# A change to a kernel

A Trainium2 kernel in raw Bass. Each change is traced through the code before it is run; then its result is given, and at the end why.

## The inputs

From the reference program:

~~~python
D_MODEL = 1024
BATCH = 1
SEQ = 512
DEPTH = 1
N_HEADS = 8
HEAD_DIM = 64
ATTN_WIDTH = N_HEADS * HEAD_DIM
KV_LATENT = 128
IDX_HEADS = 4
IDX_DIM = 32
TOPK_MAX = 256
Q_BLOCK = 128
ATTN_SCALE = HEAD_DIM ** -0.5
IDX_W_SCALE = (IDX_HEADS ** -0.5) * (IDX_DIM ** -0.5)
POOL_WINDOWS = (2, 4, 8, 16)
POOL_GROUPS = 4
POOL_GROUP_DIM = 128
POOL_WIDTH = POOL_GROUPS * POOL_GROUP_DIM
N_EXPERTS = 32
TOP_K = 4
D_FF = D_MODEL // 2
MOE_BLOCK = 512
SWIGLU_LIMIT = 7.0
SWIGLU_ALPHA = 1.702
RMS_EPS = 1e-6
COL_WIDTHS = (ATTN_WIDTH, KV_LATENT, IDX_HEADS * IDX_DIM, IDX_DIM, IDX_HEADS, POOL_WIDTH, D_MODEL, D_MODEL)
IN_WIDTH = sum(COL_WIDTHS)
SPLIT_OFFSETS = tuple(int(v) for v in np.cumsum(COL_WIDTHS)[:-1])
kernel_name = 'hybrid_dsa_pool_moe_adaln'
_drawn_inputs = setup_inputs
def setup_inputs(seed: int = 0) -> dict:
    key = jax.random.key(seed)
    ks = jax.random.split(key, 24)
    f32 = jnp.float32
    nrm = lambda k, shp, s: jax.random.normal(k, shp, f32) * s
    D = D_MODEL
    return {
        'x': nrm(ks[0], (BATCH, SEQ, D), 1.0),
        'c': nrm(ks[1], (BATCH, D), 1.0),
        'norm1_g': 1.0 + nrm(ks[2], (DEPTH, D), 0.05),
        'norm2_g': 1.0 + nrm(ks[3], (DEPTH, D), 0.05),
        'w_ada': nrm(ks[4], (DEPTH, D, 6 * D), 0.5 * D ** -0.5),
        'b_ada': nrm(ks[5], (DEPTH, 6 * D), 0.02),
        'w_in': nrm(ks[6], (DEPTH, D, IN_WIDTH), D ** -0.5),
        'kv_norm_g': 1.0 + nrm(ks[7], (DEPTH, KV_LATENT), 0.05),
        'w_uk': nrm(ks[8], (DEPTH, KV_LATENT, N_HEADS, HEAD_DIM), HEAD_DIM ** -0.5),
        'w_uv': nrm(ks[9], (DEPTH, KV_LATENT, N_HEADS, HEAD_DIM), KV_LATENT ** -0.5),
        'w_pool': nrm(ks[10], (DEPTH, POOL_GROUPS, POOL_GROUP_DIM, POOL_GROUP_DIM), POOL_GROUP_DIM ** -0.5),
        'pool_scale': 1.0 + nrm(ks[11], (DEPTH, POOL_WIDTH), 0.1),
        'w_a_up': nrm(ks[12], (DEPTH, ATTN_WIDTH, D), ATTN_WIDTH ** -0.5),
        'w_b_up': nrm(ks[13], (DEPTH, POOL_WIDTH, D), POOL_WIDTH ** -0.5),
        'w_out': nrm(ks[14], (DEPTH, D, D), D ** -0.5),
        'w_router': nrm(ks[15], (DEPTH, D, N_EXPERTS), D ** -0.5),
        'b_router': nrm(ks[16], (DEPTH, N_EXPERTS), 0.01),
        'w_gu': nrm(ks[17], (DEPTH, N_EXPERTS, D, 2 * D_FF), D ** -0.5),
        'b_gu': nrm(ks[18], (DEPTH, N_EXPERTS, 2 * D_FF), 0.02),
        'w_down': nrm(ks[19], (DEPTH, N_EXPERTS, D_FF, D), D_FF ** -0.5),
        'b_down': nrm(ks[20], (DEPTH, N_EXPERTS, D), 0.02),
        'final_g': 1.0 + nrm(ks[21], (D,), 0.05),
    }
def setup_inputs(seed=0):
    import zlib
    import numpy as np
    out = dict(_drawn_inputs(seed))
    spreads = {}
    factors = {'norm1_g': 2.991,
     'kv_norm_g': 4.879,
     'b_router': 11.006,
     'b_gu': 8.0,
     'b_down': 23.288,
     'norm2_g': 2.769}
    for name, (base, spread) in spreads.items():
        noise = np.random.default_rng([zlib.crc32(name.encode()), seed]).standard_normal(out[name].shape)
        drawn = base * np.exp(spread * noise) if base else spread * noise
        out[name] = __import__('jax').numpy.asarray(drawn.astype(out[name].dtype))
    for name, factor in factors.items():
        out[name] = (out[name] * factor).astype(out[name].dtype)
    return out
~~~

## The kernel

This version passes the check below. Parts that the changes do not touch are left out, as marked.

~~~python
import math
from contextlib import ExitStack
import concourse.bass as bass
from concourse import mybir
from concourse.alu_op_type import AluOpType as ALU
F32 = mybir.dt.float32
BF16 = mybir.dt.bfloat16
F32R = mybir.dt.float32r
U32 = mybir.dt.uint32
ACT = mybir.ActivationFunctionType
AX = mybir.AxisListType
P = 128
T, D = 512, 1024
C = T // P
KD = D // P
H, HD = 8, 64
# ... lines 17 to 23 left out
NE, TOPK, DFF = 32, 4, 512
KF = DFF // P
LIMIT, ALPHA, EPS = 7.0, 1.702, 1e-6
# ... lines 27 to 36 left out
HIDDEN = -1e30
NOWHERE = 4096.0
# ... lines 39 to 48 stand in the diff
          slots=SLOTS):
    ctx = ExitStack()
    with ctx:
        def sb(name, shape, dt=F32):
            return ctx.enter_context(nc.sbuf_tensor(name, shape, dt))
        def sem(name):
            return ctx.enter_context(nc.semaphore(name))
# ... lines 56 to 59 left out
        mix = sb("mix", [P, 4096])
        attn = sb("attn", [P, 5184])
        small = sb("small", [P, 2048])
# ... lines 63 to 67 left out
        maskb = sb("maskb", [P, 1280])
        icnt = sb("icnt", [P, PG, PAD])
        ident = sb("ident", [P, P])
# ... lines 71 to 95 left out
        cmax = sb("cmax", [P, 1])
# ... lines 97 to 102 stand in the diff
        parts = ExitStack()
        h_hi = parts.enter_context(nc.sbuf_tensor("h_hi", [P, KD, T], F32R))
        wb_hl = parts.enter_context(nc.sbuf_tensor("wb_hl", [P, 2, 2, KD, P], F32R))
        zo_hl = parts.enter_context(nc.sbuf_tensor("zo_hl", [P, 2, PG, T], F32R))
        parts.enter_context(nc.sbuf_tensor("parts_gap", [P, 4096], F32))
        h_lo = parts.enter_context(nc.sbuf_tensor("h_lo", [P, KD, T], F32R))
        parts.close()
# ... lines 110 to 124 stand in the diff
        qT = area_b[:, 2048:4096].rearrange("p (g t) -> p g t", g=PG)
        dT = qT
        h2 = area_a[:, :].rearrange("p (c d) -> p c d", c=C)
# ... lines 128 to 137 left out
        g2b = attn[:, 3072:4096]
# ... lines 139 to 156 left out
        first = natural[:, 0:C * slots].rearrange("p (c s) -> p c s", c=C)
# ... lines 158 to 160 left out
        OHE = 4
        LATE_GROUPS = {1: (2,), 2: (3,), 3: (4, 5), 4: (6, 7)}
# ... lines 163 to 165 left out
        b3 = maskb[0:3 * NE, 0:512].bitcast(BF16)
        braw = T3[0:3 * NE, 0:2, :].rearrange("p a t -> p (a t)")
        bres = uvp[0:3 * NE, :, :].rearrange("p a t -> p (a t)")
# ... lines 169 to 178 stand in the diff
        fgb = late[:, 2:4, :].rearrange("p a t -> p (a t)")
        def ada_piece(j):
            return w_ada[0, :, j * CH:(j + 1) * CH].rearrange("(p k) n -> p k n", k=KD)
        def in_piece(at, width):
            return w_in[0, :, at:at + width].rearrange("(k p) n -> p k n", p=P)
        PIECES = ([("a", j, ada_piece(j)) for j in range(4)]
# ... lines 185 to 194 left out
        FR = 4
        slot_of = [0, 1, 2, 3, 0, 1] + [2, 0, 1] + [2, 0, 2] + [1, 2, 1] + [2, 2] + [0] + [2, 1] + [0] + [2, 1]
        before = [None if n < FR else max(m for m in range(n) if slot_of[m] == slot_of[n])
                  for n in range(len(PIECES))]
        NFP = len(PIECES)
# ... lines 200 to 209 left out
        JOBS = ([("sv", 0, "D")]
# ... lines 211 to 252 left out
        number = {(k, i): n for n, (k, i, _) in enumerate(JOBS)}
        emptied = [sum(1 for j in JOBS[:n + 1] if j[2] == JOBS[n][2]) for n in range(len(JOBS))]
        def bank(kind, i=0):
# ... lines 256 to 265 left out
        job_done = sem("job_done")
# ... lines 267 to 271 left out
        h2_out, wt_out, y_begun = sem("h2_out"), sem("wt_out"), sem("y_begun")
# ... lines 273 to 285 left out
        up_ok, prod_ok = sem("up_ok"), sem("prod_ok")
        mask_ok, oh_ok, oh_used, idx_ok = sem("mask_ok"), sem("oh_ok"), sem("oh_used"), sem("idx_ok")
# ... lines 288 to 303 stand in the diff
        ov_tx, ov_xt, ov_gu, ov_gt, ov_th, ov_av = (sem("ov_" + n) for n in
                                                    ("tx", "xt", "gu", "gt", "th", "av"))
        ov_ta, ov_at, ov_dn, ov_y, ov_add = (sem("ov_" + n) for n in ("ta", "at", "dn", "y", "add"))
        ov_rk, ov_i1, ov_up, ov_wc = (sem("ov_" + n) for n in ("rk", "i1", "up", "wc"))
# ... lines 308 to 315 left out
        def spread(row, n=D):
            return row.rearrange("(o n) -> o n", o=1).broadcast_to([P, n])
        def up_source(e, q):
# ... lines 319 to 349 stand in the diff
        BLOCKS = [(kind, m) for kind, count in (("q", 4), ("pool", PG), ("gb", KD), ("ga", KD)) for m in range(count)]
# ... lines 351 to 361 left out
        def buffer_free(eng, kb):
            if turn_no[kb] >= 2:
# ... lines 364 to 366 left out
                else:
                    eng.wait_ge(job_done, number[kind, m] + 1)
        def up_w_block(kind, m):
            return piece("wb" if kind == "B" else "wa")[:, :, m * P:(m + 1) * P]
        def block_w(n):
# ... lines 372 to 378 stand in the diff
            sp.dma_start(cnd[:, 0, :], c[0, :].rearrange("(p k) -> p k", k=KD)).then_inc(c_in, 16)
            sp.dma_start(X[:, :, :], rows(x[0])).then_inc(x_in, 16)
            sp.dma_start(sv[0:16, :], b_ada[0, 0:2 * D].rearrange("(r n) -> r n", n=P)).then_inc(sv_in, 16)
            sp.dma_start(sv[16:24, :], norm1_g[0].rearrange("(r n) -> r n", n=P)).then_inc(sv_in, 16)
            sp.dma_start(sv[24:28, :], pool_scale[0].rearrange("(r n) -> r n", n=P)).then_inc(sv_in, 16)
            def used(n):
                kind, i, _ = PIECES[n]
# ... lines 386 to 393 left out
            for n, (kind, i, src) in enumerate(PIECES):
                if n >= FR:
                    used(before[n])
                sp.dma_start(piece(kind, i), src).then_inc(piece_in[slot_of[n]], 16)
                if n == 3:
                    sp.dma_start(kvgb[:, :], spread(kv_norm_g[0], LAT)).then_inc(kvg_in, 16)
                if n == 5:
                    sp.dma_start(wr[:, :, :], w_router[0].rearrange("(p k) n -> p k n", k=KD)).then_inc(wr_in, 16)
                    sp.dma_start(br[:, :], b_router[0].rearrange("(e o) -> e o", o=1)).then_inc(wr_in, 16)
# ... lines 403 to 465 stand in the diff
            for ch in range(C):
                sp.wait_ge(res_ok, ch + 1)
                sp.dma_start(rows(out[0])[:, ch, :], res[:, ch, :]).then_inc(out_done, 16)
            sp.wait_ge(out_done, 16 * C)
        @block.gpsimd
        def _(pool):
# ... lines 472 to 644 left out
        def _(act):
# ... lines 646 to 739 left out
            for g in range(NGR):
# ... lines 741 to 760 left out
                if g == 0:
                    for i in range(PG):
                        nc.scalar.activation(zT[:, i, :], job("z", i), ACT.Copy,
                                             scale=svT[:, 24 + i:25 + i]).then_inc(by_act, 1)
# ... lines 765 to 774 left out
            act.wait_ge(job_done, number["B", KD - 1] + 1)
# ... lines 776 to 778 left out
            for m in range(KD):
                src = job("ga", m)
                if m >= 2:
                    act.wait_ge(by_vec, emptied[number["A", m - 2]])
# ... lines 783 to 801 stand in the diff
                buffer_free(act, ("merged", k))
                nc.scalar.activation(merged_part(k, 0), mT[:, k, :], ACT.Copy)
                nc.scalar.activation(w_out_part(k, 0), piece("wo", 0)[:, k, :], ACT.Copy).then_inc(o_hi_ok, 1)
            def h2T_copy(ch):
                for half in range(2):
                    nc.scalar.activation(h2T[:, 4 * half:4 * half + 4, ch * P:(ch + 1) * P],
                                         job("h2T", 2 * ch + half).rearrange("p (k t) -> p k t", k=4),
                                         ACT.Copy).then_inc(by_act, 1)
# ... lines 810 to 824 left out
            logits(C - 1)
# ... lines 826 to 892 stand in the diff
            for ch in range(C):
                act.wait_ge(x2_ok, ch + 1)
                link(nc.scalar.activation(res[:, ch, :], Yin[:, ch, :], ACT.Square, accum_out=ss4[:, ch:ch + 1]))
# ... lines 896 to 898 left out
        def _(dve):
# ... lines 900 to 980 left out
                v.tensor_tensor(row, job("row", j)[32 * r:32 * r + 1, :], row, ALU.add).then_inc(by_vec, 1)
# ... lines 982 to 1051 left out
            for m in range(KD):
# ... lines 1053 to 1059 left out
                dve.wait_ge(by_act, emptied[number["ga", m]])
# ... lines 1061 to 1064 left out
                    up_low("A", m + 1)
            for k in range(1, KD):
# ... lines 1067 to 1081 stand in the diff
                dve.wait_ge(ss3_ok, ch + 1)
# ... lines 1083 to 1087 left out
            def x1_half(ch, half):
                b_ = job("out", 2 * ch + half)
                sl = slice(half * CH, (half + 1) * CH)
# ... lines 1091 to 1127 left out
            link(v.scalar_tensor_tensor(out=rankm[:, :, :], in0=b_[:, 0:C * NE].rearrange("p (c e) -> p c e", c=C),
                                        scalar=1.0, in1=mask[:, :, :], op0=ALU.add, op1=ALU.mult))
# ... lines 1130 to 1156 stand in the diff
                link(v.tensor_scalar(ixa[:, 1, lo:lo + n], b_[:, :, 0], float(P), None, ALU.mult))
                link(v.tensor_tensor(ixa[:, 1, lo:lo + n], b_[:, :, 1], ixa[:, 1, lo:lo + n], ALU.add))
# ... lines 1159 to 1167 left out
            v.tensor_tensor(first, iota[:, 0:slots].rearrange("p (a s) -> p a s", a=1).broadcast_to([P, C, slots]),
# ... lines 1169 to 1214 stand in the diff
            expert(4, 0, groups=LATE_GROUPS[4])
# ... lines 1216 to 1230 left out
                                       None, ALU.is_equal)
# ... lines 1232 to 1239 stand in the diff
                with dve.Fori(0, OVER) as r:
# ... lines 1241 to 1243 left out
                    with dve.Fori(0, NE) as e:
# ... lines 1245 to 1253 left out
                        v.tensor_scalar(ixa[:, 1, 0:1], b_[:, 0:1], float(P), None, ALU.mult).then_inc(ov_i1, 1)
                        dve.wait_ge(ov_i1, n * 2 + 1)
# ... lines 1256 to 1270 stand in the diff
                link(v.reciprocal(rstd4[:, ch:ch + 1], ss4[:, ch:ch + 1]))
                v.scalar_tensor_tensor(out=res[:, ch, :], in0=Yin[:, ch, :], scalar=rstd4[:, ch:ch + 1], in1=fgb,
                                       op0=ALU.mult, op1=ALU.mult).then_inc(res_ok, 1)
            for ch in range(C):
                dve.wait_ge(y_in[ch], 16)
                dve.wait_ge(yb_done, ch + 1)
                v.tensor_tensor(Yin[:, ch, :].rearrange("p (a n) -> p a n", a=2), ps[:, 2 * ch:2 * ch + 2, :],
                                Yin[:, ch, :].rearrange("p (a n) -> p a n", a=2), ALU.add).then_inc(x2_ok, 1)
# ... lines 1279 to 1283 left out
        def _(pe):
            mm = nc.tensor.matmul
# ... lines 1286 to 1305 left out
            for i in range(8):
# ... lines 1307 to 1309 left out
                for k in range(4):
                    at = (4 * half + k) * P
# ... lines 1312 to 1449 left out
            def h2_turn(ch):
                pe.wait_ge(h2_ok, ch + 1)
                for half in range(2):
                    b_ = start("h2T", 2 * ch + half)
                    for k in range(4):
                        at = (4 * half + k) * P
# ... lines 1456 to 1498 left out
            def turn_rows(b, done):
                for k in range(KD):
# ... lines 1501 to 1529 stand in the diff
                    pe.wait_ge(idx_ok, 2)
                for e in range(g * OHE, (g + 1) * OHE):
                    b_ = bank("ix", min(g, 1))
                    at = 3 * (e if g == 0 else e - OHE)
# ... lines 1534 to 1543 left out
            last.then_inc(tx_done, 1)
# ... lines 1545 to 1610 stand in the diff
                    with pe.Fori(0, NE) as e:
# ... lines 1612 to 1616 left out
                        pe.wait_ge(ov_xg, n * 16 + 16)
# ... lines 1618 to 1628 stand in the diff
            pe.wait_ge(onehot_ok, 1)
            pe.wait_ge(y_ok, NE)
# ... lines 1631 to 1653 left out
~~~

## The check

Each version is built for the chip and then run in the instruction-level simulator with its race detector on. The run must end, and the outputs must be finite and agree with the reference within bounds. A version can fail by a data race, a semaphore race, a deadlock, NaN or inf, wrong values, a read of memory that it has not written, or a refusal by the build. The simulator fills memory that was never written with NaN and refuses most reads of bytes that still belong to an earlier tile.

## Change 1, to the kernel above

~~~diff
--- before.py
+++ after.py
@@ -39,10 +39,10 @@
 SLOTS = 96
 HX = D + NE
 CH = 512
-HK = KD // 2
-KFR = 2
-NG = 4
-SEQ = KD + KFR
+SA, SB = 64, SLOTS - 64
+NH = 16
+RUN = 8
+PER = 6
 SIG_MAX = 1.0 / (1.0 + math.exp(-ALPHA * LIMIT))
 def trunk(nc, x, c, norm1_g, norm2_g, w_ada, b_ada, w_in, kv_norm_g, w_uk, w_uv, w_pool, pool_scale,
           w_a_up, w_b_up, w_out, w_router, b_router, w_gu, b_gu, w_down, b_down, final_g, out,
@@ -97,6 +97,7 @@
         cmaxi = sb("cmaxi", [P, 1], U32)
         sel3 = sb("sel3", [3 * NE, NE], BF16)
         WC = sb("WC", [P, 2])
+        chosen = sb("chosen", [3 * NE, 2], BF16)
         iug = sb("iug", [P, 2], U32)
         ius = sb("ius", [P, 2], U32)
         ps = ctx.enter_context(nc.psum_tensor("ps", [P, 8, CH], F32))
@@ -110,15 +111,9 @@
         X = sb("X", [P, C, D])
         ring3 = sb("ring3", [P, 4096])
         ring = [ring012[:, 0, :], ring012[:, 1, :], ring012[:, 2, :], ring3[:, :]]
-        early = ExitStack()
-        hT = early.enter_context(nc.sbuf_tensor("hT", [P, KD, T], F32))
-        area_b = early.enter_context(nc.sbuf_tensor("area_b", [P, 4096], F32))
-        area_a = early.enter_context(nc.sbuf_tensor("area_a", [P, 4096], F32))
-        early.close()
-        late = sb("late", [P, 4, T])
-        xhl = sb("xhl", [P, 2, KD, slots], F32R)
-        ahl = sb("ahl", [P, 2, KFR, slots], F32R)
-        whl = sb("whl", [P, NG, 2, D], F32R)
+        hT = sb("hT", [P, KD, T])
+        area_b = sb("area_b", [P, 4096])
+        area_a = sb("area_a", [P, 4096])
         q_latT = hT
         xn = area_a[:, :].rearrange("p (c d) -> p c d", c=C)
         zT = area_b[:, 0:2048].rearrange("p (g t) -> p g t", g=PG)
@@ -169,10 +164,13 @@
         XG = apad[:, :, :].rearrange("p g t -> p (g t)").rearrange("p (b d) -> p b d", b=2)
         xgT = mix[:, 0:KD * slots].rearrange("p (k s) -> p k s", k=KD)
         Y = mix[:, 1024:3072].rearrange("p (b d) -> p b d", b=2)
-        up1 = mix[0:slots, 3584:4096]
-        th = attn[0:slots, 512:1024]
-        av = attn[0:slots, 1024:1536]
-        actT = attn[:, 1536:1536 + KF * slots].rearrange("p (k s) -> p k s", k=KF)
+        up1, th, av = (t.rearrange("p (c q) -> p c q", c=3) for t in
+                       (mix[:, 3584:3584 + 3 * P], attn[:, 512:512 + 3 * P], attn[:, 1024:1024 + 3 * P]))
+        actT = attn[:, 1536:1536 + 3 * P].rearrange("p (c s) -> p c s", c=3)
+        by_chunk = ps[:, 0:2, :].rearrange("p b n -> p (b n)")[:, 0:6 * P].rearrange("p (c u q) -> p c u q", c=3, u=2)
+        gates, ups = by_chunk[:, :, 0, :], by_chunk[:, :, 1, :]
+        b3_of = maskb[0:3 * NE, 0:512].bitcast(BF16).rearrange("p (u g c q) -> p g c u q", u=2, g=2, c=2)
+        late = small[:, :].rearrange("p (a t) -> p a t", a=4)
         combine = late[:, 0, :]
         place31 = late[0:slots, 1, 0:C]
         bdn = Y[P - NE:P, 1, :]
@@ -288,16 +286,13 @@
         b3_ok = sem("b3_ok")
         act_chain, dve_chain, pool_chain = sem("act_chain"), sem("dve_chain"), sem("pool_chain")
         xg_in = [sem("xg_in0"), sem("xg_in1")]
-        up_in = [[sem(f"up_in{p_}_{q}") for q in range(4)] for p_ in range(2)]
-        down_in = [sem("down_in0"), sem("down_in1")]
+        half_in = [sem(f"half_in{i}") for i in range(NH)]
+        half_used = sem("half_used")
         tx_done = sem("tx_done")
         first_ok = sem("first_ok")
         th_ok, av_ok = sem("th_ok"), sem("av_ok")
-        hi_ok, lo_ok = sem("hi_ok"), sem("lo_ok")
-        granule_used = sem("granule_used")
-        xh_ok, xl_ok = sem("xh_ok"), sem("xl_ok")
-        ta_done, actT_ok, dn_done, y_ok = sem("ta_done"), sem("actT_ok"), sem("dn_done"), sem("y_ok")
-        ah_ok, al_ok = sem("ah_ok"), sem("al_ok")
+        xg_ok = sem("xg_ok")
+        ta_done, actT_ok, y_ok = sem("ta_done"), sem("actT_ok"), sem("y_ok")
         y_added = sem("y_added")
         ov_go, ov_w, ov_oh, ov_ix, ov_idx, ov_xg = (sem("ov_" + n) for n in
                                                     ("go", "w", "oh", "ix", "idx", "xg"))
@@ -319,31 +314,19 @@
             gu = w_gu[0, bass.ds(e, 1), :, :].rearrange("a (p k) n -> p (a k n)", k=KD)
             return gu[:, q * PAIR:(q + 1) * PAIR]
         def down_source(e, q):
-            dn = w_down[0, bass.ds(e, 1), :, :].rearrange("a (p k) n -> p (a k n)", k=KF)
-            return dn[:, q * PAIR:(q + 1) * PAIR]
+            dn = w_down[0, bass.ds(e, 1), :, :].rearrange("a (k p) n -> p (a k) n", k=KF)
+            return dn[:, 2 * q:2 * q + 2, :]
         PAIR = 2 * D
-        up_home = [[ring[slot_of[NFP - 3]], ring[FR - 1]], [ring[slot_of[NFP - 2]], ring[slot_of[NFP - 1]]]]
-        down_home = X[:, :, :].rearrange("p c d -> p (c d)")
-        Yin = up_home[0][0].rearrange("p (c d) -> p c d", c=C)
-        res = up_home[1][0].rearrange("p (c d) -> p c d", c=C)
-        def up_half(parity, q):
-            return up_home[parity][q // 2][:, (q % 2) * PAIR:(q % 2 + 1) * PAIR]
-        def down_half(q):
-            return down_home[:, q * PAIR:(q + 1) * PAIR]
-        def up_at(e, i):
-            return i if isinstance(e, int) and e == 0 else e * SEQ - KFR + i
-        def down_at(e, i):
-            if isinstance(e, int) and e == NE - 1:
-                return NE * SEQ - KFR + i
-            return e * SEQ + SEQ - KFR + KD + i
-        def up_buffer(e, parity, i):
-            return up_at(e if isinstance(e, int) else 2 + parity, i) % NG
-        def down_buffer(e, parity, i):
-            return down_at(e if isinstance(e, int) else 2 + parity, i) % NG
-        def gu_part(parity, i):
-            return up_half(parity, i // 2)[:, (i % 2) * D:(i % 2 + 1) * D]
-        def down_part(i):
-            return down_half(i // 2)[:, (i % 2) * D:(i % 2 + 1) * D]
+        homes = [area_b[:, :], ring[slot_of[NFP - 3]], ring3[:, :], ring[slot_of[NFP - 2]], ring[slot_of[NFP - 1]],
+                 hT[:, :, :].rearrange("p k t -> p (k t)"), X[:, :, :].rearrange("p c d -> p (c d)"), area_a[:, :]]
+        Yin = homes[0].rearrange("p (c d) -> p c d", c=C)
+        res = homes[1].rearrange("p (c d) -> p c d", c=C)
+        def half_home(n):
+            return homes[n % NH // 2][:, (n % 2) * PAIR:(n % 2 + 1) * PAIR]
+        def up_no(e, q):
+            return q if isinstance(e, int) and e == 0 else e * PER - 2 + q
+        def down_no(e, q):
+            return e * PER + (4 if isinstance(e, int) and e == NE - 1 else 8) + q
         def front_came(eng, kind, i=0):
             n = place[kind, i]
             eng.wait_ge(piece_in[slot_of[n]], 16 * (slot_of[:n + 1].count(slot_of[n])))
@@ -372,7 +355,7 @@
             kind, m = BLOCKS[n]
             return piece(kind, m // 4)[:, :, (m % 4) * P:(m % 4 + 1) * P]
         def turned(b):
-            return ps[:, b, :].rearrange("p (k s) -> p k s", k=4)[:, :, 0:slots]
+            return ps[:, b:b + 2, :].rearrange("p b (k s) -> p (b k) s", k=4)[:, :, 0:slots]
         block = ctx.enter_context(nc.Block())
         @block.sync
         def _(sp):
@@ -403,63 +386,59 @@
             sp.wait_ge(job_done, number["ga", KD - 1] + 1)
             for ch in range(C):
                 sp.dma_start(X[:, ch, :], rows(x[0])[:, ch, :]).then_inc(x_back[ch], 16)
-            def load_up(e, parity, q):
-                sp.dma_start(up_half(parity, q), up_source(e, q)).then_inc(up_in[parity][q], 16)
-            def load_down(e, q):
-                sp.dma_start(down_half(q), down_source(e, q)).then_inc(down_in[q], 16)
+            def load_up(e, q, n):
+                sp.dma_start(half_home(n), up_source(e, q)).then_inc(half_in[n % NH], 16)
+            def load_down(e, q, n):
+                sp.dma_start(half_home(n).rearrange("p (k n) -> p k n", k=2), down_source(e, q)).then_inc(half_in[n % NH], 16)
+            load_up(0, 0, 0)
+            load_up(0, 1, 1)
             used(NFP - 3)
-            load_up(0, 0, 0)
-            load_up(0, 0, 1)
+            load_up(0, 2, 2)
+            load_up(0, 3, 3)
             sp.wait_ge(job_done, number["out", 2 * C - 2] + 1)
-            load_up(0, 0, 2)
-            load_up(0, 0, 3)
-            load_up(1, 1, 0)
-            load_up(1, 1, 1)
+            for q in range(4):
+                load_up(1, q, 4 + q)
             used(NFP - 1)
-            load_up(1, 1, 2)
-            load_up(1, 1, 3)
+            load_down(0, 0, 8)
+            load_down(0, 1, 9)
+            sp.wait_ge(job_done, number["rout", C - 1] + 1)
+            load_up(2, 0, 10)
+            load_up(2, 1, 11)
             sp.wait_ge(y_begun, 16 * C)
-            load_down(0, 0)
-            load_down(0, 1)
-            sp.wait_ge(job_done, number["rout", C - 1] + 1)
+            load_up(2, 2, 12)
+            load_up(2, 3, 13)
+            sp.wait_ge(tx_done, 1)
+            sp.wait_ge(h2_out, 16 * C)
+            load_down(1, 0, 14)
+            load_down(1, 1, 15)
             sp.dma_start(bdn, b_down[0]).then_inc(bd_in, 16)
             sp.dma_start(fgb, spread(final_g)).then_inc(fg_in, 16)
-            def up_split(e, i):
-                sp.wait_ge(lo_ok, up_at(e, i) + 1)
-            def refill(e, b, this=True, next_=True):
-                for q in (2, 3):
-                    up_split(e, 2 * q + 1)
-                    if this:
-                        load_up(e + 2, b, q)
-                sp.wait_ge(lo_ok, down_at(e - 1, KFR - 1) + 1)
-                load_down(e, 0)
-                if next_:
-                    for q in (0, 1):
-                        up_split(e + 1, 2 * q + 1)
-                        load_up(e + 3, 1 - b, q)
-                sp.wait_ge(dn_done, e)
-                load_down(e, 1)
-            for q in range(4):
-                up_split(0, 2 * q + 1)
-                load_up(2, 0, q)
+            def refill(e, r):
+                for q in range(4):
+                    sp.wait_ge(half_used, up_no(e, q) - NH + 1)
+                    load_up(e, q, r * PER - 2 + q)
+                for q in range(2):
+                    sp.wait_ge(half_used, down_no(e - 1, q) - NH + 1)
+                    load_down(e - 1, q, r * PER + 2 + q)
+            for e in range(3, RUN):
+                refill(e, e)
+            with sp.Fori(1, NE // RUN - 1) as i:
+                for r in range(RUN):
+                    refill(i * RUN + r, r)
+            for e in range(NE - RUN, NE):
+                refill(e, e)
             for q in range(2):
-                up_split(1, 2 * q + 1)
-                load_up(3, 1, q)
-            with sp.Fori(0, NE // 2 - 2) as i:
-                refill(i * 2 + 1, 1)
-                refill(i * 2 + 2, 0)
-            refill(NE - 3, 1, next_=False)
-            refill(NE - 2, 0, this=False, next_=False)
-            refill(NE - 1, 1, this=False, next_=False)
+                sp.wait_ge(half_used, down_no(NE - 1, q) - NH + 1)
+                load_down(NE - 1, q, down_no(NE - 1, q))
             most = sp.value_load(cmaxi[0:1, 0:1], min_val=0, max_val=T)
             with sp.If(most > slots):
                 with sp.Fori(0, OVER) as r:
                     with sp.Fori(0, NE) as e:
                         sp.wait_ge(ov_go, r * NE + e + 1)
                         for q in range(4):
-                            sp.dma_start(up_half(0, q), up_source(e, q)).then_inc(ov_w, 16)
+                            sp.dma_start(half_home(q), up_source(e, q)).then_inc(ov_w, 16)
                         for q in range(2):
-                            sp.dma_start(down_half(q), down_source(e, q)).then_inc(ov_w, 16)
+                            sp.dma_start(half_home(4 + q).rearrange("p (k n) -> p k n", k=2), down_source(e, q)).then_inc(ov_w, 16)
             sp.wait_ge(moe_done, 1)
             for ch in range(C):
                 sp.dma_start(Yin[:, ch, :], rows(y_dram)[:, ch, :]).then_inc(y_in[ch], 16)
@@ -783,19 +762,6 @@
                 nc.scalar.activation(relu[:, m % 2, :], src, ACT.Tanh, scale=0.5).then_inc(by_act, 1)
                 up_high("A", m)
                 block_high(block_no["ga", m] + 2)
-            def hi_part(n, buf, part):
-                if not isinstance(n, int) or n >= NG:
-                    act.wait_ge(granule_used, n - NG + 1)
-                nc.scalar.activation(whl[:, buf, 0, :], part, ACT.Copy).then_inc(hi_ok, 1)
-            def up_high_parts(e, parity, lo, hi, half_e):
-                for i in range(lo, hi):
-                    if i % 2 == 0:
-                        act.wait_ge(up_in[parity][i // 2], half_e * 16 + 16)
-                    hi_part(up_at(e, i), up_buffer(e, parity, i), gu_part(parity, i))
-            def down_high_parts(e, parity):
-                act.wait_ge(down_in[0], e * 16 + 16)
-                for i in range(KFR):
-                    hi_part(down_at(e, i), down_buffer(e, parity, i), down_part(i))
             for k in range(KD):
                 front_came(act, "wo", 0)
                 act.wait_ge(by_vec, emptied[number["A", k]])
@@ -826,67 +792,55 @@
             act.wait_ge(nm_ok, 1)
             for ch in range(C):
                 nc.scalar.activation(ex[:, ch, :], lg[:, ch, 0:NE], ACT.Exp, bias=nm1[:, ch:ch + 1]).then_inc(ex_ok, 1)
-            up_high_parts(0, 0, 0, 2, 0)
-            def xgT_copy(ok):
-                nc.scalar.activation(xgT[:, 0:4, :], turned(4), ACT.Copy)
-                nc.scalar.activation(xgT[:, 4:8, :], turned(5), ACT.Copy).then_inc(ok, 1)
-            def rows_high(e):
+            def rows_copy(e, b):
                 act.wait_ge(tx_done, e + 1)
-                nc.scalar.activation(xhl[:, 0, 0:4, :], turned(4), ACT.Copy)
-                nc.scalar.activation(xhl[:, 0, 4:8, :], turned(5), ACT.Copy).then_inc(xh_ok, 1)
+                nc.scalar.activation(chosen[:, b:b + 1], sel3[:, bass.ds(e, 1)], ACT.Copy)
+                nc.scalar.activation(xgT[:, :, :], turned(4), ACT.Copy).then_inc(xg_ok, 1)
             def gate_sigmoid(e):
-                act.wait_ge(granule_used, up_at(e, KD))
-                nc.scalar.activation(th, ps[0:slots, 0, :], ACT.Sigmoid, scale=ALPHA).then_inc(th_ok, 1)
+                act.wait_ge(half_used, up_no(e, 3) + 1)
+                nc.scalar.activation(th, gates, ACT.Sigmoid, scale=ALPHA).then_inc(th_ok, 1)
             def token_weights(e, b):
                 nc.scalar.activation(WC[0:slots, b:b + 1], XG[0:slots, b, bass.ds(e + D, 1)], ACT.Copy).then_inc(wc_ok, 1)
+            def turned_act():
+                return ps[:, 6, 0:3 * P].rearrange("p (c s) -> p c s", c=3)
             def actT_copy(e):
                 act.wait_ge(ta_done, e + 1)
-                nc.scalar.activation(actT[:, KFR:KF, :], turned(6)[:, KFR:KF, :], ACT.Copy).then_inc(actT_ok, 1)
-                nc.scalar.activation(ahl[:, 0, :, :], turned(6)[:, 0:KFR, :], ACT.Copy).then_inc(ah_ok, 1)
-            def expert(e, b, half_e, last=False):
-                up_high_parts(e, b, HK, KD, half_e)
-                down_high_parts(e - 1, 1 - b)
-                if not last:
-                    up_high_parts(e + 1, 1 - b, 0, 2, half_e + b)
+                nc.scalar.activation(actT, turned_act(), ACT.Copy).then_inc(actT_ok, 1)
+            def expert(e, b, last=False):
                 gate_sigmoid(e)
                 if not last:
-                    rows_high(e + 1)
-                    up_high_parts(e + 1, 1 - b, 2, HK, half_e + b)
+                    rows_copy(e + 1, 1 - b)
                 actT_copy(e)
                 if not last:
                     act.wait_ge(y_ok, e)
                     token_weights(e + 1, 1 - b)
-            rows_high(0)
-            act.wait_ge(h2_out, 16 * C)
-            up_high_parts(0, 0, 2, KD, 0)
+            rows_copy(0, 0)
             act.wait_ge(xg_in[0], 16)
             token_weights(0, 0)
-            up_high_parts(1, 1, 0, 2, 0)
             gate_sigmoid(0)
-            rows_high(1)
+            rows_copy(1, 1)
             token_weights(1, 1)
-            up_high_parts(1, 1, 2, HK, 0)
             actT_copy(0)
-            expert(1, 1, 0)
-            expert(2, 0, 1)
+            expert(1, 1)
+            expert(2, 0)
             with act.Fori(1, NE // 2 - 1) as i:
-                expert(i * 2 + 1, 1, i)
-                expert(i * 2 + 2, 0, i + 1)
+                expert(i * 2 + 1, 1)
+                expert(i * 2 + 2, 0)
             act.wait_ge(wtT_done, 1)
             nc.scalar.activation(combine[P - NE:P, :], ps[P - NE:P, 7, :], ACT.Copy).then_inc(wtT_ok, 1)
-            expert(NE - 1, 1, NE // 2 - 1, last=True)
-            down_high_parts(NE - 1, 1)
+            expert(NE - 1, 1, last=True)
             most = act.value_load(cmaxi[0:1, 0:1], min_val=0, max_val=T)
             with act.If(most > slots):
                 with act.Fori(0, OVER) as r:
                     with act.Fori(0, NE) as e:
                         n = r * NE + e
                         act.wait_ge(ov_tx, n + 1)
-                        xgT_copy(ov_xt)
-                        act.wait_ge(ov_gu, n * 2 + 1)
-                        nc.scalar.activation(th, ps[0:slots, 0, :], ACT.Sigmoid, scale=ALPHA).then_inc(ov_th, 1)
+                        nc.scalar.activation(chosen[:, 0:1], sel3[:, bass.ds(e, 1)], ACT.Copy)
+                        nc.scalar.activation(xgT[:, :, :], turned(4), ACT.Copy).then_inc(ov_xt, 1)
+                        act.wait_ge(ov_gu, n + 1)
+                        nc.scalar.activation(th, gates, ACT.Sigmoid, scale=ALPHA).then_inc(ov_th, 1)
                         act.wait_ge(ov_ta, n + 1)
-                        nc.scalar.activation(actT[:, :, :], turned(6), ACT.Copy).then_inc(ov_at, 1)
+                        nc.scalar.activation(actT, turned_act(), ACT.Copy).then_inc(ov_at, 1)
                         nc.scalar.activation(WC[0:slots, 0:1], XG[0:slots, 0, bass.ds(e + D, 1)], ACT.Copy).then_inc(ov_wc, 1)
             act.wait_ge(ss_ok, 1)
             link(nc.scalar.activation(ss4[:, 0:1], eps, ACT.Sqrt))
@@ -1067,15 +1021,6 @@
                 merged_low(k)
             dve.wait_ge(rows_in, 64)
             link(v.scalar_tensor_tensor(out=A2b, in0=A2b, scalar=1.0, in1=n2b, op0=ALU.add, op1=ALU.mult))
-            def lo_part(n, buf, part):
-                dve.wait_ge(hi_ok, n + 1)
-                v.tensor_tensor(whl[:, buf, 1, :], part, whl[:, buf, 0, :], ALU.subtract).then_inc(lo_ok, 1)
-            def up_low_parts(e, parity, lo, hi):
-                for i in range(lo, hi):
-                    lo_part(up_at(e, i), up_buffer(e, parity, i), gu_part(parity, i))
-            def down_low_parts(e, parity):
-                for i in range(KFR):
-                    lo_part(down_at(e, i), down_buffer(e, parity, i), down_part(i))
             def by_k(row):
                 return row.rearrange("p (q k) -> p k q", k=KD)
             def h2_rows(ch):
@@ -1130,27 +1075,16 @@
             v.tensor_copy(cmaxi[:, :], cmax[:, :])
             v.tensor_scalar(rankm[:, :, :], rankm[:, :, :], -1.0, None, ALU.add).then_inc(by_vec, 1)
             dve.wait_ge(by_vec, emptied[number["rank", 0]])
-            def rows_low(e):
-                dve.wait_ge(xh_ok, e + 1)
-                for half in range(2):
-                    ks = slice(4 * half, 4 * half + 4)
-                    last = v.tensor_tensor(xhl[:, 1, ks, :], turned(4 + half), xhl[:, 0, ks, :], ALU.subtract)
-                last.then_inc(xl_ok, 1)
-            def act_low(e):
-                dve.wait_ge(ah_ok, e + 1)
-                v.tensor_tensor(ahl[:, 1, :, :], turned(6)[:, 0:KFR, :], ahl[:, 0, :, :], ALU.subtract).then_inc(al_ok, 1)
-            def by_f(row):
-                return row.rearrange("s (q k) -> s k q", k=KF)
             def activate(up_done, th_done, gate, prod, done, n):
                 dve.wait_ge(*up_done)
-                v.tensor_scalar(up1, ps[0:slots, 1, :], LIMIT + 1.0, 1.0 - LIMIT, ALU.min, ALU.max).then_inc(gate, 1)
+                v.tensor_scalar(up1, ups, LIMIT + 1.0, 1.0 - LIMIT, ALU.min, ALU.max).then_inc(gate, 1)
                 dve.wait_ge(gate, n)
                 dve.wait_ge(*th_done)
                 v.scalar_tensor_tensor(out=up1, in0=th, scalar=SIG_MAX, in1=up1, op0=ALU.min,
                                        op1=ALU.mult).then_inc(prod, 1)
                 dve.wait_ge(prod, n)
-                v.scalar_tensor_tensor(out=av.rearrange("s (k q) -> s k q", k=KF), in0=by_f(ps[0:slots, 0, :]),
-                                       scalar=LIMIT, in1=by_f(up1), op0=ALU.min, op1=ALU.mult).then_inc(done, 1)
+                v.scalar_tensor_tensor(out=av, in0=gates, scalar=LIMIT, in1=up1, op0=ALU.min,
+                                       op1=ALU.mult).then_inc(done, 1)
             def token_rows(b_, lo, n):
                 b_ = b_[:, 0:3 * n].rearrange("p (e a) -> p e a", a=3)
                 v.tensor_scalar(ixa[:, 0, lo:lo + n], b_[:, :, 2], -NOWHERE, NOWHERE, ALU.mult, ALU.add)
@@ -1169,46 +1103,37 @@
                             rankm[:, :, 0:1].broadcast_to([P, C, slots]), ALU.is_equal).then_inc(first_ok, 1)
             one_hot(0)
             token_softmax()
-            up_low_parts(0, 0, 0, 2)
             one_hot(1)
-            rows_low(0)
             dve.wait_ge(oh_used, 1)
             token_rows(bank("ix", 0), 0, OHE).then_inc(idx_ok, 1)
-            up_low_parts(0, 0, 2, KD)
             dve.wait_ge(oh_used, 2)
             token_rows(bank("ix", 1), OHE, OHE).then_inc(idx_ok, 1)
+            def weigh(b, done):
+                for g in range(2):
+                    sl = slice(g * CH, (g + 1) * CH)
+                    v.scalar_tensor_tensor(out=Y[0:SA, b, sl], in0=ps[SA * g:SA * (g + 1), 2, :], scalar=WC[0:SA, b:b + 1],
+                                           in1=g2b[0:SA, sl], op0=ALU.mult, op1=ALU.mult)
+                for j in range(4):
+                    sl = slice(j * 2 * P, (j + 1) * 2 * P)
+                    last = v.scalar_tensor_tensor(out=Y[SA:slots, b, sl], in0=ps[SB * j:SB * (j + 1), 3, 0:2 * P],
+                                                  scalar=WC[SA:slots, b:b + 1], in1=g2b[SA:slots, sl],
+                                                  op0=ALU.mult, op1=ALU.mult)
+                last.then_inc(done, 1)
             def weighted(e, b, reused=True):
-                dve.wait_ge(dn_done, e + 1)
+                dve.wait_ge(half_used, down_no(e, 1) + 1)
                 dve.wait_ge(wc_ok, e + 1)
                 if reused:
                     dve.wait_ge(y_added, e * 16 - 16)
-                for half in range(2):
-                    sl = slice(half * CH, (half + 1) * CH)
-                    last = v.scalar_tensor_tensor(out=Y[0:slots, b, sl], in0=ps[0:slots, 2 + half, :],
-                                                  scalar=WC[0:slots, b:b + 1], in1=g2b[0:slots, sl],
-                                                  op0=ALU.mult, op1=ALU.mult)
-                last.then_inc(y_ok, 1)
+                weigh(b, y_ok)
             def gated(e):
-                activate((granule_used, up_at(e, KD)), (th_ok, e + 1), up_ok, prod_ok, av_ok, e + 1)
-            def expert(e, b, reused=True, last=False, groups=()):
-                up_low_parts(e, b, HK, KD)
-                down_low_parts(e - 1, 1 - b)
+                activate((half_used, up_no(e, 3) + 1), (th_ok, e + 1), up_ok, prod_ok, av_ok, e + 1)
+            def expert(e, b, reused=True, groups=()):
                 for g in groups:
                     one_hot(g)
-                if not last:
-                    up_low_parts(e + 1, 1 - b, 0, 2)
                 gated(e)
-                if not last:
-                    rows_low(e + 1)
-                    up_low_parts(e + 1, 1 - b, 2, HK)
                 weighted(e - 1, 1 - b, reused)
-                act_low(e)
             dve.wait_ge(g2_in, 16)
-            up_low_parts(1, 1, 0, 2)
             gated(0)
-            rows_low(1)
-            up_low_parts(1, 1, 2, HK)
-            act_low(0)
             expert(1, 1, reused=False, groups=LATE_GROUPS[1])
             expert(2, 0, reused=False, groups=LATE_GROUPS[2])
             expert(3, 1, groups=LATE_GROUPS[3])
@@ -1232,8 +1157,7 @@
             last.then_inc(onehot_ok, 1)
             dve.wait_ge(bd_in, 16)
             v.tensor_tensor(bdn, bdn, g2b[P - NE:P, :], ALU.mult).then_inc(bd_ok, 1)
-            expert(NE - 1, 1, last=True)
-            down_low_parts(NE - 1, 1)
+            expert(NE - 1, 1)
             weighted(NE - 1, 1)
             most = dve.value_load(cmaxi[0:1, 0:1], min_val=0, max_val=T)
             with dve.If(most > slots):
@@ -1256,15 +1180,10 @@
                         v.tensor_tensor(ixa[:, 1, 0:1], b_[:, 1:2], ixa[:, 1, 0:1], ALU.add).then_inc(ov_i1, 1)
                         dve.wait_ge(ov_i1, n * 2 + 2)
                         v.tensor_tensor(iug[:, 0:1], ixa[:, 0, 0:1], ixa[:, 1, 0:1], ALU.add).then_inc(ov_idx, 1)
-                        activate((ov_gu, n * 2 + 2), (ov_th, n + 1), ov_up, ov_gt, ov_av, n + 1)
+                        activate((ov_gu, n + 1), (ov_th, n + 1), ov_up, ov_gt, ov_av, n + 1)
                         dve.wait_ge(ov_wc, n + 1)
                         dve.wait_ge(ov_dn, n + 1)
-                        for half in range(2):
-                            sl = slice(half * CH, (half + 1) * CH)
-                            last = v.scalar_tensor_tensor(out=Y[0:slots, 0, sl], in0=ps[0:slots, 2 + half, :],
-                                                          scalar=WC[0:slots, 0:1], in1=g2b[0:slots, sl],
-                                                          op0=ALU.mult, op1=ALU.mult)
-                        last.then_inc(ov_y, 1)
+                        weigh(0, ov_y)
             dve.wait_ge(fg_in, 16)
             def result(ch):
                 dve.wait_ge(ss4_ok, ch + 1)
@@ -1501,29 +1420,50 @@
                     last = nc.tensor.transpose(ps[:, 4 + k // 4, (k % 4) * P:(k % 4) * P + slots],
                                                XG[0:slots, b, k * P:(k + 1) * P], ident[0:slots, 0:slots])
                 last.then_inc(done, 1)
-            def biases(e, half):
+            def biases(b):
                 pe.wait_ge(b3_ok, 1)
-                mm(ps[0:slots, half, :], sel3[:, bass.ds(e, 1)].broadcast_to([3 * NE, slots]), b3[:, half * CH:(half + 1) * CH],
-                   start=True, stop=False)
-            def up_whole(e, done):
-                for half in range(2):
-                    biases(e, half)
-                    for k in range(KD):
-                        last = mm(ps[0:slots, half, :], xgT[:, k, :], gu_part(0, k)[:, half * CH:(half + 1) * CH], start=False,
-                                  stop=(k == KD - 1))
-                    last.then_inc(done, 1)
-            def up_parts(e, parity, lo, hi):
-                if lo == 0:
-                    for half in range(2):
-                        biases(e, half)
-                for k in range(lo, hi):
-                    pe.wait_ge(lo_ok, up_at(e, k) + 1)
-                    at = up_buffer(e, parity, k)
-                    for a, b in ((0, 0), (0, 1), (1, 0)):
-                        for half in range(2):
-                            last = mm(ps[0:slots, half, :], xhl[:, a, k, :], whl[:, at, b, half * CH:(half + 1) * CH],
-                                      start=False, stop=(k == KD - 1 and a == 1))
-                    last.then_inc(granule_used, 1)
+                for g in range(2):
+                    mm(ps[SA * g:SA * (g + 1), 0, :], chosen[:, b:b + 1].broadcast_to([3 * NE, SA]), b3_of[:, g, :, :, :],
+                       start=True, stop=False, tile_position=(0, SA * g))
+                for j in range(4):
+                    mm(ps[SB * j:SB * (j + 1), 1, 0:2 * P], chosen[:, b:b + 1].broadcast_to([3 * NE, SB]),
+                       b3_of[:, j // 2, j % 2, :, :], start=True, stop=False, tile_position=(0, SB * j))
+            def up_pair(q, w):
+                w = w.rearrange("p (k u g c q) -> p k g c u q", k=2, u=2, g=2, c=2)
+                for i in range(2):
+                    k = 2 * q + i
+                    for g in range(2):
+                        mm(ps[SA * g:SA * (g + 1), 0, :], xgT[:, k, 0:SA], w[:, i, g, :, :, :], start=False,
+                           stop=(k == KD - 1), tile_position=(0, SA * g))
+                    for j in range(4):
+                        last = mm(ps[SB * j:SB * (j + 1), 1, 0:2 * P], xgT[:, k, SA:slots], w[:, i, j // 2, j % 2, :, :],
+                                  start=False, stop=(k == KD - 1), tile_position=(0, SB * j))
+                return last
+            def down_pair(q, w):
+                w = w.rearrange("p (k n) -> p k n", k=2)
+                for i in range(2):
+                    k = 2 * q + i
+                    for g in range(2):
+                        mm(ps[SA * g:SA * (g + 1), 2, :], actT[:, k % 2, SA * (k // 2):SA * (k // 2) + SA],
+                           w[:, i, g * CH:(g + 1) * CH], start=(k == 0), stop=(k == KF - 1), tile_position=(0, SA * g))
+                    for j in range(4):
+                        last = mm(ps[SB * j:SB * (j + 1), 3, 0:2 * P], actT[:, 2, SB * k:SB * (k + 1)],
+                                  w[:, i, 2 * P * j:2 * P * (j + 1)], start=(k == 0), stop=(k == KF - 1),
+                                  tile_position=(0, SB * j))
+                return last
+            def came(n, rounds):
+                pe.wait_ge(half_in[n % NH], rounds * 48 + n // NH * 16 + 16)
+            def up(e, r, rounds=0):
+                biases(r % 2)
+                for q in range(4):
+                    n = q if isinstance(e, int) and e == 0 else r * PER - 2 + q
+                    came(n, rounds)
+                    up_pair(q, half_home(n)).then_inc(half_used, 1)
+            def down(e, r, rounds=0):
+                for q in range(2):
+                    n = down_no(e, q) if isinstance(e, int) else r * PER + 8 + q
+                    came(n, rounds)
+                    down_pair(q, half_home(n)).then_inc(half_used, 1)
             def places(g):
                 pe.wait_ge(oh_ok, g + 1)
                 if g == 2:
@@ -1545,66 +1485,44 @@
             places(0)
             start("ix", 1)
             places(1)
-            pe.wait_ge(xl_ok, 1)
-            up_parts(0, 0, 0, KD)
+            pe.wait_ge(xg_ok, 1)
+            up(0, 0)
             def turn_act(done):
-                for k in range(KF):
-                    last = nc.tensor.transpose(ps[:, 6, k * P:k * P + slots], av[:, k * P:(k + 1) * P],
-                                               ident[0:slots, 0:slots])
+                for c in range(3):
+                    last = nc.tensor.transpose(ps[:, 6, c * P:(c + 1) * P], av[:, c, :], ident[:, :])
                 last.then_inc(done, 1)
-            def down(done):
-                for half in range(2):
-                    for k in range(KF):
-                        last = mm(ps[0:slots, 2 + half, :], actT[:, k, :], down_part(k)[:, half * CH:(half + 1) * CH],
-                                  start=(k == 0), stop=(k == KF - 1))
-                last.then_inc(done, 1)
-            def down_parts(e, parity):
-                pe.wait_ge(actT_ok, e + 1)
-                pe.wait_ge(al_ok, e + 1)
-                for i in range(KFR):
-                    pe.wait_ge(lo_ok, down_at(e, i) + 1)
-                    at = down_buffer(e, parity, i)
-                    for a, b in ((0, 0), (0, 1), (1, 0)):
-                        for half in range(2):
-                            last = mm(ps[0:slots, 2 + half, :], ahl[:, a, i, :], whl[:, at, b, half * CH:(half + 1) * CH],
-                                      start=(i == 0 and a + b == 0), stop=False)
-                    last.then_inc(granule_used, 1)
-                pe.wait_ge(down_in[1], e * 16 + 16)
-                for k in range(KFR, KF):
-                    for half in range(2):
-                        last = mm(ps[0:slots, 2 + half, :], actT[:, k, :], down_part(k)[:, half * CH:(half + 1) * CH],
-                                  start=False, stop=(k == KF - 1))
-                last.then_inc(dn_done, 1)
-            def expert(e, b, half_e, first=False, last=False, groups=()):
+            def expert(e, b, half_e, r, rounds=0, groups=(), first=False, last=False):
                 if not first:
-                    pe.wait_ge(xl_ok, e + 1)
-                    up_parts(e, b, 0, KD)
+                    pe.wait_ge(xg_ok, e + 1)
+                    up(e, r, rounds)
                 if not last:
                     pe.wait_ge(xg_in[1 - b], (half_e + b) * 16 + 16)
                     turn_rows(1 - b, tx_done)
                 for g in groups:
                     places(g)
                 if not first:
+                    pe.wait_ge(actT_ok, e)
                     if not isinstance(e, int) or e > 1:
                         pe.wait_ge(y_ok, e - 1)
-                    down_parts(e - 1, 1 - b)
+                    down(e - 1, r - 1, rounds)
                 pe.wait_ge(av_ok, e + 1)
                 turn_act(ta_done)
-            expert(0, 0, 0, first=True)
-            for e in range(1, 6):
-                expert(e, e % 2, e // 2, groups=LATE_GROUPS.get(e, ()))
-            with pe.Fori(3, NE // 2 - 1) as i:
-                expert(i * 2, 0, i)
-                expert(i * 2 + 1, 1, i)
-            expert(NE - 2, 0, NE // 2 - 1)
+            for e in range(RUN):
+                expert(e, e % 2, e // 2, e, groups=LATE_GROUPS.get(e, ()), first=(e == 0))
+            with pe.Fori(1, NE // RUN - 1) as i:
+                for r in range(RUN):
+                    expert(i * RUN + r, r % 2, i * (RUN // 2) + r // 2, r, i)
+            for e in range(NE - RUN, NE - 1):
+                expert(e, e % 2, e // 2, e)
             pe.wait_ge(wt_ok, 1)
             for ch in range(C):
                 last = mm(ps[P - NE:P, 7, ch * P:(ch + 1) * P], wts[:, ch, :], ident[:, :], start=True, stop=True,
                           tile_position=(0, P - NE))
             last.then_inc(wtT_done, 1)
-            expert(NE - 1, 1, NE // 2 - 1, last=True)
+            expert(NE - 1, 1, NE // 2 - 1, NE - 1, last=True)
+            pe.wait_ge(actT_ok, NE)
             pe.wait_ge(y_ok, NE - 1)
-            down_parts(NE - 1, 1)
+            down(NE - 1, NE - 1)
             most = pe.value_load(cmaxi[0:1, 0:1], min_val=0, max_val=T)
             with pe.If(most > slots):
                 with pe.Fori(0, OVER) as r:
@@ -1618,11 +1536,16 @@
                         turn_rows(0, ov_tx)
                         pe.wait_ge(ov_xt, n + 1)
                         pe.wait_ge(ov_w, n * 96 + 96)
-                        up_whole(e, ov_gu)
+                        biases(0)
+                        for q in range(4):
+                            last = up_pair(q, half_home(q))
+                        last.then_inc(ov_gu, 1)
                         pe.wait_ge(ov_av, n + 1)
                         turn_act(ov_ta)
                         pe.wait_ge(ov_at, n + 1)
-                        down(ov_dn)
+                        for q in range(2):
+                            last = down_pair(q, half_home(4 + q))
+                        last.then_inc(ov_dn, 1)
                 pe.wait_ge(ov_y, OVER * NE)
             pe.wait_ge(wtT_ok, 1)
             pe.wait_ge(bd_ok, 1)
~~~

### Trace

1. The hunks, in order.
 - Constants: `SA, SB = 64, 32`, `NH=16`, `RUN=8`, `PER=6`.
 - `chosen` [96,2] BF16 is added.
 - `hT`, `area_b` and `area_a` become permanent. `xhl`, `ahl` and `whl` go, and `late` becomes a view of `small`.
 - `up1`, `th`, `av` and `actT` become three chunks over 128 partitions. `gates` and `ups` become views over banks 0 and 1.
 - Semaphores: `half_in[16]`, `half_used` and `xg_ok` replace eighteen others.
 - Homes and numbering functions are rewritten, `turned` spans two banks, and the SP loads change.
 - ACT loses the high parts and gains `rows_copy`. DVE loses the low parts and gains `weigh`.
 - PE gets column-tiled `biases`, `up_pair` and `down_pair`. The overflow path follows.

2. Space and semaphores. The old early region held 3 x 16384 = 49152 bytes per partition, and the late set reused it with 12160 x 4 = 48640. The new permanent tiles take 49152, so only `chosen` is new, at 4 bytes before padding. Removed semaphores: 8 + 2 + 8 = 18. Added: 16 + 1 + 1 = 18. Both counts close.

3. Do the numbers of the half ring agree?
 - `up_no` gives 0..3, 4..7, 10..13, 16..19. `down_no` gives 8,9 then 14,15. The PE order up0, up1, down0, up2, down1 consumes 0, 1, 2 and so on in sequence.
 - Last trips: up(31) is 184..187, down(30) is 188,189, and down(31) uses 190,191 through the special +4.
 - In the PE loop with i=1, r=0, n=-2. Python gives n%16=14 and n//16=-1, so the wait is 48-16+16=48. The true number 46 is the third load of home 14, which is 48. For down(e-1), r-1=-1 gives n=2 against a true 50: wait 48+16=64, the fourth load.
 - A middle trip, i=2, r=3: n=16..19, wait 96+16+16=128. The true number 112 is the eighth load of home 0, which is 128. These close.

4. Can a refill overwrite a half that PE still reads? SP waits `half_used >= up_no(e, q) - NH + 1`. For n=16 that is 1, after `up_pair` of half 0. For down(2), n=20, it waits 5. The increments ride on the last matmul of each pair, and the Trainium skill's TensorE page states that matmuls complete in program order. Two loads of one home never overlap. This closes.

5. Initial homes. Ring slot 0 waits `used(NFP - 3)`, ring3 and ring slot 2 wait the same `out` job as before, and ring slot 1 waits `used(NFP - 1)`. hT waits the last `rout`, X waits `y_begun`, and area_a waits `h2_out` with `tx_done`. area_b is taken after the last `ga`. The printed residents are zT, qT and dT; lines 128 to 137 are left out, so no other resident can be shown. Likewise, other users of `small` are not printed.

6. Does the chunk layout hold?
 - For g=1, bank 0 partitions 64..127 hold columns (c,u,q) of F chunks 2 and 3 for slots 0..63. Bank 1 columns 0..255, partitions 32j.., hold chunk j for slots 64..95. All 128 x 768 elements of `by_chunk` are written.
 - The transpose puts chunk k=2g+c at `actT[:, k % 2, 64*(k//2)...]` and chunk k of the tail slots at `actT[:, 2, 32*k...]`. `down_pair` reads exactly these. The down source is now `(k p)`, matching q as the partition.
 - `weigh` returns bank 2 to Y[0:64] and bank 3 to Y[64:96] with columns 256j. Its SBUF inputs start at 0 or 64 together, and the shifted operand is PSUM. The values agree.

7. Accumulation flags. Each `start=True` covers one bank on its own quadrants: 64g in banks 0 and 2, 32j in banks 1 and 3. By the Trainium skill's PSUM page, groups in different quadrants of one bank are independent. Closed.

8. `chosen` and `sel3`. ACT writes column b before `xg_ok`, and PE reads after it. The old reader of that column, up(e-2), finished before `half_used` reached `up_no(e-1, 3) + 1`. ACT reads `sel3` without `b3_ok`. After the first expert, its wait on `tx_done` follows a gather that follows index work. The writer of `sel3` is in left-out lines, so no fault is shown.

9. Rewriting xgT, actT and banks 4, 5, 6. xgT(e+1) is written after up(e) is used. `turn_rows` for e+1 follows `xg_ok >= e + 1`. actT(e) is written after `ta_done`, behind down(e-1) on PE. `turn_act(e)` follows `actT_ok >= e`. Banks 2 and 3 wait `y_ok >= e - 1`. Banks 0 and 1 are next written after `av_ok`, covering both readers. No cycle appears among gate, rows, down and weigh.

10. What do ACT and DVE read just after up(e)? ACT does `act.wait_ge(half_used, up_no(e, 3) + 1)` and then `activation(th, gates, ...)`. DVE waits for the same value through `activate((half_used, up_no(e, 3) + 1), ...)` and at once issues `v.tensor_scalar(up1, ups, ...)`. Its wait on `th_done` comes only after that read. Before the change the reads were `ps[0:slots, 0, :]` on ACT and `ps[0:slots, 1, :]` on DVE, in different banks.
 Now `gates` is columns 0..127 and 256..383 of bank 0 and 0..127 of bank 1, while `ups` is columns 128..255 and 384..511 of bank 0 and 128..255 of bank 1, both on all four quadrants. For e=0 both are released by `half_used >= 4`.

11. Does anything order these two reads? `th_ok` orders only the DVE instructions after this first read, and `up_ok` is waited on by DVE alone in printed lines. Nothing does. The bytes are disjoint and both are reads, so values alone would not race. The Trainium skill's PSUM page, however, counts ScalarE read with VectorE read on one bank and quadrant as a collision, even at disjoint columns, and reports wrong data. The overflow path repeats it, both engines waiting `ov_gu` at n+1.

12. Weighing. Numbering, layout, refills and flags close. The met fault is the simultaneous ACT and DVE access to banks 0 and 1, from the first expert on. It is fairly certain by the hardware rule; whether the detector reports a pair of reads is the remaining doubt. The forecast is a PSUM bank conflict.

Verdict before the run: it fails with a data race (chance of passing: 48 in 100).

### Result

The version failed with a data race.

~~~text
PsumBankConflict: PSUM bank conflict (core 0): Activation READ(ps) and the earlier DVE READ(ps) both use PSUM bank 0, partitions 0-31, and nothing orders them: the earlier instruction is DVE instruction #463 and engine Activation is only synchronized with DVE instructions through #458.
Prior Instruction I-2782 : DVE TensorScalarPtr wait:S[half_used]>=4 out=[dt.float32@mix_set+3584:[[4096, 128], [1, 384]]] in=[dt.float32@ps_set+128:[[4096, 128], [256, 3], [1, 128]], 8, -6] op0=AluOpType.min reverse0=False op1=AluOpType.max reverse1=False apply_transpose=False is_tensor_scalar_addr=False is_scalar_tensor_tensor=False is_tensor_tensor_scan=False negate_second_output=False  update:S[up_ok]++1
Current Instruction I-1736 : ACT Activation wait:S[half_used]>=4 out=[dt.float32@attn_set+512:[[5184, 128], [1, 384]]] in=[dt.float32@ps_set:[[4096, 128], [256, 3], [1, 128]], 0, 1.702, 0] func=ActivationFunctionType.Sigmoid  update:S[th_ok]++1
~~~

## Trying a fix

Steps 10 and 11: #463 is the `ups` clamp updating `up_ok`, I-1736 the `gates` sigmoid updating `th_ok`; both wait `half_used` 4. One order is needed. Taking the existing `th_done` wait before the clamp gives it on both banks, and in the overflow calls of `activate`.

~~~diff
--- before.py
+++ after.py
@@ -1078,7 +1078,7 @@
             def activate(up_done, th_done, gate, prod, done, n):
                 dve.wait_ge(*up_done)
+                dve.wait_ge(*th_done)
                 v.tensor_scalar(up1, ups, LIMIT + 1.0, 1.0 - LIMIT, ALU.min, ALU.max).then_inc(gate, 1)
                 dve.wait_ge(gate, n)
-                dve.wait_ge(*th_done)
                 v.scalar_tensor_tensor(out=up1, in0=th, scalar=SIG_MAX, in1=up1, op0=ALU.min,
                                        op1=ALU.mult).then_inc(prod, 1)
~~~

Every DVE read of banks 0 and 1 now follows the sigmoid, and `av_ok` still precedes PE's next writes there. The sigmoid waits only on `half_used`, so no cycle forms, and no count or space changes. The remaining risk is a fault the first one hid: residents of `small` under `late`, of `area_b`, or of partitions 96 to 127 of `attn`, all in lines left out, and the later rounds of the half ring. Chance of passing: 71 in 100.

The patched version passed the check.

The run confirms that the moved wait orders the expert reads on banks 0 and 1. It does not show whether the overflow path ran, and the patched version was not run on a chip. The forecast's "waits only on `half_used`" holds for the main path; in overflow the sigmoid follows `act.wait_ge(ov_gu, n + 1)`. The patch cures the fault and gives up the overlap of clamp and sigmoid, which the shared banks forbid.

## Why change 1 failed

The deciding rule is in the message and in the page that step 11 cites: two engines may not touch one bank and quadrant unordered, reads included. That page measured such reads ending in error status and wrong data, so a chip would be harmed when the accesses overlap. Before the change the unordered first reads used separate banks, and the later DVE read of bank 0 already followed `th_done`.

The trace in hindsight. The forecast was right, and steps 10 and 11 decided it. The result settles the doubt of step 12: the detector does report a pair of reads on disjoint bytes. The patch moves the wait inside `activate`, which the overflow path also calls, so the same order holds there by the code. Steps 5 and 8 leaned on left-out lines for the residents of `area_b`, the users of `small` and the writer of `sel3`; the pass of the patched version suggests that these are ordered in the simulated run, but does not show the unseen lines.

To carry over. When a PSUM layout change interleaves operands that formerly had separate banks, recheck every pair of accesses by two different engines among TensorE, ScalarE and VectorE by bank and quadrant, reads included, and see that the ordering wait stands before the later engine's first access.
